# A change to a kernel

A Trainium2 kernel in raw Bass. Each change is traced through the code before it is run; then its result is given, and at the end why.

## The inputs

From the reference program:

~~~python
D_MODEL = 2048
BATCH = 1
SEQ = 256
DEPTH = 2
D_MIX = D_MODEL
RET_HEADS = 4
RET_DIM = D_MIX // 4
RET_HEAD_DIM = RET_DIM // RET_HEADS
RET_CHUNK = 128
ROPE_BASE = 10000.0
HG_HEADS = 4
HG_DIM = D_MIX // 4
HG_HEAD_DIM = HG_DIM // HG_HEADS
HG_CHUNK = 64
M_DIM = D_MIX - RET_DIM - HG_DIM
M_HEAD_DIM = 64
M_HEADS = M_DIM // M_HEAD_DIM
M_GROUPS = 2
M_STATE = 128
M_CONV = 4
M_CHUNK = 128
M_CONV_DIM = M_DIM + 2 * M_GROUPS * M_STATE
D_FF = 4 * D_MODEL
DEEPNORM_ALPHA = (2 * DEPTH) ** 0.25
DEEPNORM_BETA = (8 * DEPTH) ** -0.25
LN_EPS = 1e-5
RMS_EPS = 1e-6
N_ADA = 6
IN_SPLITS = (RET_DIM, RET_DIM, RET_DIM, RET_DIM,
             HG_DIM, HG_DIM, HG_DIM, HG_DIM,
             M_DIM, M_CONV_DIM, M_HEADS)
IN_COLS = 4 * RET_DIM + 4 * HG_DIM + M_DIM + M_CONV_DIM + M_HEADS
kernel_name = "hymba_style_ret_hgrn2_ssd_deepnorm_adaln"
_drawn_inputs = setup_inputs
def setup_inputs(seed: int = 0) -> dict:
    key = jax.random.key(seed)
    ks = jax.random.split(key, 20)
    f32 = jnp.float32
    nrm = lambda k, shp, s: jax.random.normal(k, shp, f32) * s
    dt0 = jnp.exp(jax.random.uniform(ks[12], (DEPTH, M_HEADS), f32, math.log(1e-3), math.log(1e-1)))
    return {
        "x": nrm(ks[0], (BATCH, SEQ, D_MODEL), 1.0),
        "c": nrm(ks[1], (BATCH, D_MODEL), 1.0),
        "positions": jnp.tile(jnp.arange(SEQ, dtype=jnp.int32)[None], (BATCH, 1)),
        "lb_logits": nrm(ks[2], (DEPTH, HG_DIM), 0.1),
        "w_in": nrm(ks[3], (DEPTH, D_MODEL, IN_COLS), D_MODEL ** -0.5),
        "w_out": nrm(ks[4], (DEPTH, D_MIX, D_MODEL), D_MIX ** -0.5 * DEEPNORM_BETA),
        "w_ada": nrm(ks[5], (DEPTH, D_MODEL, N_ADA * D_MODEL), 0.3 * D_MODEL ** -0.5),
        "b_ada": nrm(ks[6], (DEPTH, N_ADA * D_MODEL), 0.02),
        "ln_g": 1.0 + nrm(ks[7], (DEPTH, 2, D_MODEL), 0.02),
        "ln_b": nrm(ks[8], (DEPTH, 2, D_MODEL), 0.02),
        "hg_norm_w": 1.0 + nrm(ks[9], (DEPTH, HG_DIM), 0.02),
        "m_conv_w": nrm(ks[10], (DEPTH, M_CONV, M_CONV_DIM), M_CONV ** -0.5),
        "m_conv_b": nrm(ks[11], (DEPTH, M_CONV_DIM), 0.02),
        "m_dt_bias": dt0 + jnp.log(-jnp.expm1(-dt0)),
        "m_a_log": jnp.log(jax.random.uniform(ks[13], (DEPTH, M_HEADS), f32, 1.0, 16.0)),
        "m_d": 1.0 + nrm(ks[14], (DEPTH, M_HEADS), 0.02),
        "m_norm_w": 1.0 + nrm(ks[15], (DEPTH, M_DIM), 0.02),
        "w1": nrm(ks[16], (DEPTH, D_MODEL, D_FF), D_MODEL ** -0.5),
        "w2": nrm(ks[17], (DEPTH, D_FF, D_MODEL), D_FF ** -0.5 * DEEPNORM_BETA),
    }
def setup_inputs(seed=0):
    import zlib
    import numpy as np
    out = dict(_drawn_inputs(seed))
    spreads = {}
    factors = {'lb_logits': 5.962, 'hg_norm_w': 8.0, 'm_conv_b': 5.687, 'm_d': 8.0, 'm_norm_w': 7.327}
    for name, (base, spread) in spreads.items():
        noise = np.random.default_rng([zlib.crc32(name.encode()), seed]).standard_normal(out[name].shape)
        drawn = base * np.exp(spread * noise) if base else spread * noise
        out[name] = __import__('jax').numpy.asarray(drawn.astype(out[name].dtype))
    for name, factor in factors.items():
        out[name] = (out[name] * factor).astype(out[name].dtype)
    return out
~~~

## The kernel

This version passes the check below. Parts that the changes do not touch are left out, as marked.

~~~python
import math
from contextlib import ExitStack
import numpy as np
import concourse.bass as bass
from concourse import mybir
ALU = mybir.AluOpType
ACT = mybir.ActivationFunctionType
AX = mybir.AxisListType
F32 = mybir.dt.float32
F32R = mybir.dt.float32r
BF16 = mybir.dt.bfloat16
I32 = mybir.dt.int32
ds = bass.ds
P = 128
D = 2048
SEQ = 256
DEPTH = 2
KT = D // P
DFF = 4 * D
# ... lines 20 to 26 stand in the diff
NUNIT = NPASS * KT
FF0 = 9
TAIL, LAST_TAIL = 4, 6
H_AT = {0: 0, 1: 1, 2: 2, 4: 3, 6: 4, 8: 5, 10: 6, 12: 7}
# ... lines 31 to 33 left out
ALPHA = (2 * DEPTH) ** 0.25
# ... lines 35 to 50 stand in the diff
C1 = 6.28125
# ... lines 52 to 54 left out
K_ID, K_TRI, K_DG = 0, 128, 128 + 384
K_KEEP = K_DG + 1024
K_ML = K_KEEP
K_LM, K_FREQ = K_ML + 9 * 128, K_ML + 9 * 128 + 1024
K_ALL = K_FREQ + 64
T_C, T_HGW, T_CB, T_MNW, T_CW, T_LB, T_LNG, T_LNB = 192, 208, 216, 240, 256, 352, 360, 408
def constants():
# ... lines 62 to 81 left out
    expo = np.linspace(0.0, 1.0, 64, dtype=np.float32)
# ... lines 83 to 89 stand in the diff
            size = int(np.prod(shape[1:])) * (2 if dt == BF16 else 4)
            if at is None:
                at = place["at"]
                place["at"] += (size + 31) // 32 * 32
            t = nc.alloc_sbuf_tensor_at(name, shape, dt, offset=at)
            return t
# ... lines 96 to 101 stand in the diff
        T2h = sb("T2h", [P, KT, SEQ], F32R)
# ... lines 103 to 105 left out
        RAW = sb("RAW", [P, RAW_SLOTS, UW])
# ... lines 107 to 109 left out
        ACC = sb("ACC", [P, UW])
        K = sb("K", [P, K_KEEP])
        MLR = sb("MLR", [P, 9 * P], F32R)
        LM = sb("LM", [P, 8 * P], BF16)
        COS = sb("COS", [P, 2, 64])
        SIN = sb("SIN", [P, 2, 64])
        PT = sb("PT", [P, 456])
        ADA = sb("ADA", [P, DEPTH * 96])
        CT = sb("CT", [P, KT])
# ... lines 119 to 123 left out
        SC = sb("SC", [P, 2, KT])
        SH = sb("SH", [P, 2, KT])
# ... lines 126 to 142 left out
        SSQ = sb("SSQ", [P, 8])
        DTC = sb("DTC", [P, 2, 2, 16])
# ... lines 145 to 152 left out
        def W(name, kb, shape, dt=F32):
            return sb(name, shape, dt, at=w_at + kb * KB)
# ... lines 155 to 193 left out
        TX = W("TX", 0, [P, 4, SEQ])
# ... lines 195 to 198 left out
        GB = W("GB", 16, [P, D])
# ... lines 200 to 207 stand in the diff
        FREQ = W("FREQ", 12, [P, 64])
        POSI = sb("POSI", [P, 2], I32, at=w_at + 13 * KB)
        POSF = W("POSF", 14, [P, 2])
        ANG = W("ANG", 16, [P, 2, 64])
        RND = W("RND", 17, [P, 2, 64])
        S2 = W("S2", 18, [P, 2, 64])
        E16 = W("E16", 19, [P, KT])
        LX = W("LX", 20, [P, 8])
        LMX = W("LMX", 21, [P, 4])
        AL = W("AL", 22, [16, DEPTH])
        PS = ctx.enter_context(nc.psum_tensor("PS", [P, 8, 512], F32))
        PB = [PS[:, i, :] for i in range(8)]
        class Signal:
            def __init__(self, name, per=0, first=0):
                self.sem = ctx.enter_context(nc.semaphore(name))
# ... lines 223 to 250 stand in the diff
        rs_in = Signal("rs_in", 5)
# ... lines 252 to 261 left out
        hg_lo = Signal("hg_lo", 1)
# ... lines 263 to 321 left out
        pro_in = Signal("pro_in")
        pro_x = Signal("pro_x")
        pro_T = Signal("pro_T")
        pro_pt = Signal("pro_pt")
        pro_act = Signal("pro_act")
        pro_c = Signal("pro_c")
        pro_cT = Signal("pro_cT")
        pro_k = Signal("pro_k")
        pro_lm = Signal("pro_lm")
        pro_dve = Signal("pro_dve")
# ... lines 332 to 340 left out
        w_in_r = w_in.rearrange("l k n -> (l k) n")
        w_out_r = w_out.rearrange("l k n -> (l k) n")
        w_ada_r = w_ada.rearrange("l k n -> (l k) n")
# ... lines 344 to 350 left out
        ones = K[:, K_TRI + P:K_TRI + P + 1]
# ... lines 352 to 366 left out
        def work(p, b):
            return PB[4 * (1 - p % 2) + b]
        def split_unit(g, m):
            return m < 2 * KT and (g > 0 or m >= KT)
        def ff_pass(g, m):
            if split_unit(g, m):
                return 10 + m // 8
# ... lines 374 to 383 stand in the diff
            return (a - 64) % ADR_SLOTS
# ... lines 385 to 395 stand in the diff
            before = sum(u <= n for u in BY_POOL[layer])
            if by_pool(layer, n):
                return lo_pool.sem, lo_pool.at(layer, before)
            return lo_done.sem, lo_done.at(layer, n + 1 - before)
# ... lines 400 to 406 stand in the diff
            return width(n // KT) if n < FF0 * KT else UW
# ... lines 408 to 411 left out
        def _(sp):
            def ada_load(a):
                q, k = divmod(a, 16)
                if a >= 64 + ADR_SLOTS:
                    sp.wait_ge(ada_mac.sem, ada_added(a - ADR_SLOTS))
                row, col = ADA_SEQ[q] // 12 * D + k * P, ADA_SEQ[q] % 12 * UW
                sp.dma_start(ADR[:, adr_slot(a), :], w_ada_r[row:row + P, col:col + UW]
# ... lines 419 to 443 stand in the diff
                            src = w_out_r[ds(layer * D + OUT_ORDER[kt] * P, P), (p - 7) * UW:(p - 6) * UW]
# ... lines 445 to 461 left out
            for i in range(8):
                r, ch = divmod(i, 4)
                sp.wait_ge(x_out.sem, i + 1)
                cols = slice(ch * 512, (ch + 1) * 512)
                sp.dma_start(out_r[:, r, cols], X[:, r, cols]).then_inc(out_done.sem, 16)
            sp.wait_ge(out_done.sem, 16 * 8)
        @block.gpsimd
        def _(pool):
            link = Order(pool, order["pool"])
            pool.memset(EPS[:, :], LN_EPS)
# ... lines 472 to 485 stand in the diff
                    pool.wait_ge(gated.sem, gated.at(layer, k + b + 1))
                    xc = X[:, r, col:col + 512]
                    pool.tensor_tensor(xc, xc, Y4[:, b, :], ALU.add).then_inc(x_add.sem, 1)
# ... lines 489 to 546 left out
        def _(act):
# ... lines 548 to 565 left out
            for dst, src in ((CS[:, :], c.rearrange("b (t p) -> (b t) p", p=P)), (K[:, 0:P], consts[:, 0:P])):
# ... lines 567 to 572 stand in the diff
                act.dma_start(dst, src, allow_slow_non_contiguous=True).then_inc(pro_in.sem, 16)
            act.wait_ge(pro_T.sem, 1)
# ... lines 575 to 585 stand in the diff
                act.wait_ge(unit_done.sem, unit_done.at(layer, n + 1) - W_SLOTS)
                act.activation(WH[:, wh_slot(layer, n), 0:w], RAW[:, k, 0:w], ACT.Copy).then_inc(hi_done.sem, 1)
            def t_out(tt_, src, k, dst, hi_sig, scale, bias):
                for j in range(2):
# ... lines 590 to 593 left out
                    act.activation(dst[:, j, :], cols, ACT.Identity, bias=b, scale=s).then_inc(hi_sig.sem, 1)
            def h_tiles(layer, s, b):
                if b == 0:
                    act.wait_ge(cols_set.sem, cols_set.at(layer, s + 1))
                if b == 0:
                    act.wait_ge(xT_first.sem, xT_first.at(layer, s + 1))
                for j in range(2):
                    if b or j:
                        act.wait_ge(xT.sem, xT.at(layer, 8 * s + b + 1))
                    kt = 2 * b + j
                    cols = x_bank(layer, s, kt)[:, j * SEQ:(j + 1) * SEQ]
                    bias, scale = SH[:, s, kt:kt + 1], SC[:, s, kt:kt + 1]
# ... lines 606 to 611 stand in the diff
                act.wait_ge(t2_T.sem, t2_T.at(layer, which))
# ... lines 613 to 633 left out
            def layer_norm(layer, s, n):
# ... lines 635 to 641 left out
                if 2 * layer + s + 1 < 2 * DEPTH:
# ... lines 643 to 649 stand in the diff
# ... lines 650 to 673 left out
            def conv_tap3(layer, p, src, dst, first, count):
                act.wait_ge(set_free.sem, set_free.at(layer, p + 1))
                for j in range(count):
                    t = first + j
                    act.activation(dst[:, j, :], src[:, j, :], ACT.Identity, bias=cCB[:, t:t + 1],
                                   scale=cCW[:, 3, t:t + 1]).then_inc(cv_in.sem, 1)
            def hg_out(layer, i, p):
# ... lines 681 to 683 left out
                act.activation(LF[:, t, h * P:(h + 1) * P], o, ACT.Copy)
# ... lines 685 to 717 stand in the diff
# ... lines 718 to 842 left out
        def _(dve):
            link = Order(dve, order["dve"])
            tt, ts, stt = dve.tensor_tensor, dve.tensor_scalar, dve.scalar_tensor_tensor
            def ada_mul(a):
                q, k = divmod(a, 16)
# ... lines 848 to 854 stand in the diff
                    ins = stt(ACC[:, :], w, CT[:, k:k + 1], ACC[:, :], ALU.mult, ALU.add)
                ins.then_inc(ada_mac.sem, 1)
            def ada_out(sum_count, col, bank_ap):
                dve.wait_ge(ada_sum.sem, sum_count)
# ... lines 859 to 865 stand in the diff
                    ins = stt(gb, work(p, 2 + h)[:, :], 1.0, gb, ALU.add, ALU.add)
                ins.then_inc(ada_cols.sem, 1)
            def conditioning_out(q, p, b):
# ... lines 869 to 882 stand in the diff
                dve.tensor_copy(cMNW[:, :], PT[:, ds(layer * 8 + T_MNW, 8)])
                dve.tensor_copy(cCW[:, :, :], PT[:, ds(layer * 48 + T_CW, 48)])
                dve.tensor_copy(cLB[:, :], LBT[:, ds(layer * 4, 4)])
                dve.tensor_copy(cOML[:, :], OML[:, ds(layer * 4, 4)])
                dve.tensor_copy(cMD[:, :], MD[:, ds(layer * 16, 16)])
                dve.tensor_copy(cDTB[:, :], DTB[:, ds(layer, 1)])
                dve.tensor_copy(cNA[:, :], NA[:, ds(layer, 1)])
            def tables():
# ... lines 891 to 904 left out
                ts(ANG[:, :, :], ANG[:, :, :], 3.1415925, -3.1415925, ALU.min, ALU.max).then_inc(pro_dve.sem, 1)
            def tables_end():
                dve.wait_ge(pro_act.sem, 5)
                ts(NA[:, :], AL[:, :], -1.0, None, ALU.mult)
                link(tt(LMX[:, :], LX[:, 0:4], LX[:, 4:8], ALU.add))
                link(dve.reciprocal(LMX[:, :], LMX[:, :]))
                dve.memset(LBT[:, 0:4], 0.0)
                link(tt(LBT[:, 4:8], LX[:, 4:8], LMX[:, :], ALU.mult))
# ... lines 913 to 944 stand in the diff
                tt(WL[:, k, 0:w], RAW[:, k, 0:w], WH[:, wh_slot(layer, n), 0:w].bitcast(F32),
                   ALU.subtract).then_inc(lo_done.sem, 1)
# ... lines 947 to 949 left out
            def h_lo(layer, s, b):
                for kt in (2 * b, 2 * b + 1):
                    t_lo(TX, hT_tx, hT_tx.at(layer, 16 * s + kt + 1), kt, HTh[:, kt, :], HTl[:, kt, :], hT_ready)
# ... lines 953 to 1094 left out
            def sub_layer_cols(layer, s):
                a0, li = layer * 96 + 48 * s, 2 * layer + s - 1
                dve.wait_ge(ada_cols.sem, cols_at(layer, 3 + 6 * s))
                sc, sh, shift = SC[:, s, :], SH[:, s, :], ADA[:, ds(a0, 16)]
                if li < 0:
                    ts(sc, ADA[:, ds(a0 + 16, 16)], 1.0, None, ALU.add)
                    dve.tensor_copy(sh, shift).then_inc(cols_set.sem, 1)
                else:
                    link(ts(sc, ADA[:, ds(a0 + 16, 16)], 1.0, None, ALU.add))
                    link(tt(sh, sc, PT[:, T_LNB + 16 * li:T_LNB + 16 * li + 16], ALU.mult))
                    tt(sh, sh, shift, ALU.add)
                    tt(sc, sc, PT[:, T_LNG + 16 * li:T_LNG + 16 * li + 16], ALU.mult).then_inc(cols_set.sem, 1)
# ... lines 1107 to 1116 left out
            def hg_mask(layer, i, p):
# ... lines 1118 to 1124 left out
                    dve.wait_ge(hg_o.sem, hg_o.at(layer, i))
# ... lines 1126 to 1144 stand in the diff
                            lo_split(layer, n + AHEAD)
# ... lines 1146 to 1149 left out
                        if at == (8, 11):
                            sub_layer_cols(layer, 1)
# ... lines 1152 to 1161 stand in the diff
                                ts(fh, fh, cOML[:, h:h + 1], cLB[:, h:h + 1], ALU.mult, ALU.add
# ... lines 1163 to 1169 stand in the diff
                            ins.then_inc(hg_lo.sem, 1)
# ... lines 1171 to 1348 left out
        def _(pe):
            mm, tr = pe.matmul, pe.transpose
            def ada_sums(mac_count, bank_ap):
                pe.wait_ge(ada_mac.sem, mac_count)
                for i in range(8):
                    ins = mm(bank_ap[:, i:i + 1], ACC[:, i * P:(i + 1) * P], ones, start=True, stop=True)
                ins.then_inc(ada_sum.sem, 1)
            def gate_sums(mac_count, p):
                pe.wait_ge(ada_mac.sem, mac_count)
                for h in range(2):
                    ins = mm(work(p, 2 + h)[:, :], ones_all, ACC[:, h * 512:(h + 1) * 512], start=True, stop=True)
# ... lines 1360 to 1373 stand in the diff
            for j, rows in enumerate((P, P, 104, 96)):
# ... lines 1375 to 1377 left out
            def x_transpose(layer, s, b):
                if b >= 4:
                    pe.wait_ge(hT_tx.sem, hT_tx.at(layer, 16 * s + 2 * (b - 4) + 2))
                if b == 3 and (layer or s):
                    pe.wait_ge(hT_tx.sem, hT_tx.at(layer, 16 * s + 2))
                pe.wait_ge(x_ready.sem, x_ready.at(layer, 6 * s + (2 if b == 0 else 4 if b < 4 else 6)) - 6)
                for j in range(2):
                    for r in range(2):
                        kt = 2 * b + j
                        ins = tr(x_bank(layer, s, kt)[:, j * SEQ + r * P:j * SEQ + (r + 1) * P],
                                 X[:, r, kt * P:(kt + 1) * P], ident)
# ... lines 1389 to 1411 stand in the diff
                for i, (a, w) in enumerate(((HTh, WH), (HTh, WL), (HTl, WH))):
                    if i == 0:
                        pe.wait_ge(hT_hi.sem, hT_hi.at(layer, 16 * s + kt + 1))
                    if i == 2:
                        pe.wait_ge(hT_ready.sem, hT_ready.at(layer, 16 * s + kt + 1))
                    for j in range(8):
                        dst = bank(p, j // 2)[:, (j % 2) * SEQ:(j % 2 + 1) * SEQ]
                        ins = mm(dst, w[:, slot[w is WL], j * P:(j + 1) * P], a[:, kt, :],
                                 start=first and i == 0 and j % 2 == 0, stop=last and i == 2, skip_group_check=True)
                ins.then_inc(unit_done.sem, 1)
# ... lines 1422 to 1513 left out
            def rows_to_t2(src, bank_of, n):
                for j in range(n):
                    for r in range(2):
# ... lines 1517 to 1526 stand in the diff
                    if p == 3:
                        pe.wait_ge(hg_ms.sem, hg_ms.at(layer, 4))
                        pe.wait_ge(hg_sx.sem, hg_sx.at(layer, 2))
                    if p == 4:
# ... lines 1531 to 1540 left out
                        pe.wait_ge(t2_hi.sem, t2_hi.at(layer, 16))
# ... lines 1542 to 1552 stand in the diff
                                    ins = tr(work(1, t)[:, h * P:(h + 1) * P], E[:, 2 * h + t, :], ident)
                            ins.then_inc(hg_logT.sem, 1)
                        if p in (2, 3) and kt in HG_X:
                            i = (p - 2) * 4 + HG_X.index(kt)
                            if i == 0:
                                pe.wait_ge(hg_lo.sem, hg_lo.at(layer, 1))
# ... lines 1559 to 1686 left out
                for g in range(GROUPS):
                    for m in range(4 * KT):
# ... lines 1689 to 1720 left out
                        if n in ADA_DUE[layer]:
# ... lines 1722 to 1727 left out
                            else:
# ... lines 1729 to 1735 stand in the diff
                mm(work(15, ch)[:, :], ident, LNB[:, ch * 512:(ch + 1) * 512], start=True, stop=False)
# ... lines 1737 to 1742 left out
def kernel(**inputs):
# ... lines 1744 to 1747 left out
    arrays, args = {}, []
    for name in _INS + ["consts"]:
# ... lines 1750 to 1755 stand in the diff
    return r.results[0]["out_0"]
~~~

## The check

Each version is built for the chip and then run in the instruction-level simulator with its race detector on. The run must end, and the outputs must be finite and agree with the reference within bounds. A version can fail by a data race, a semaphore race, a deadlock, NaN or inf, wrong values, a read of memory that it has not written, or a refusal by the build. The simulator fills memory that was never written with NaN and refuses most reads of bytes that still belong to an earlier tile. The race detector takes semaphore waits and drains, with what follows from them, as order. Queue order serves between TensorE's matmuls and transposes, except in the row-tile case below; on another engine it does not order a compute instruction's write after an earlier compute instruction's read, whatever the distance. It also counts as data races, when nothing orders them, two engines on one PSUM bank and 32-partition quadrant, reads included; two matmuls from different row tiles of one tiling mode into one bank and quadrant; and two Pool instructions in which different Q7 cores both read or both write the same 16 partitions, the cores being counted from each operand's start partition. A wait on an engine's compute instruction covers its earlier compute instructions. Most reads of SBUF or PSUM bytes last written under another tensor's name are refused, padding included.

## Change 1, to the kernel above

~~~diff
--- before.py
+++ after.py
@@ -20,7 +20,16 @@
 IN_COLS = 6672
 UW = 1024
 RAW_SLOTS, W_SLOTS, ADR_SLOTS = 9, 6, 3
-PRO_SLOTS = 16
+PRO_SLOTS = 4
+FIRST = [[(1, 1), (0, 0), (0, 1), (1, 0)] if 1 <= b <= 4 else [(0, 0), (0, 1), (1, 0), (1, 1)] for b in range(8)]
+FIRST_TILES = [(b, 2 * b + j, which) for b in range(8) for j, which in FIRST[b]]
+BY_TENSOR = [4 * b for b in range(1, 5)]
+BY_VECTOR = [i for i in range(32) if i not in BY_TENSOR]
+FIRST_UNITS = [[(0, 2 * b), (0, 2 * b + 1)] + ([(1, 2 * b - 8), (1, 2 * b - 7)] if b >= 4 else []) for b in range(8)]
+FIRST_ORDER = [u for units in FIRST_UNITS for u in units]
+EARLY = len(FIRST_ORDER)
+PASS0_END = FIRST_ORDER.index((0, 15)) + 1
+PRE = {1: 8, 3: 9, 4: 10, 8: 12, 9: 13, 11: 14, 15: 15}
 AHEAD = 4
 ADA_LAG = 5
 NPASS = 25
@@ -35,16 +44,17 @@
 LN_EPS, RMS_EPS = 1e-5, 1e-6
 ADA_SEQ = [0, 1, 2, 3, 6, 7, 8, 9, 4, 5, 10, 11, 12, 13, 14, 15, 18, 19, 20, 21, 16, 17, 22, 23]
 ADA_POS = {q: s for s, q in enumerate(ADA_SEQ)}
-ADA_PLAN = [[(6, 0, 18), (7, 19, 34), (8, 35, 50), (9, 75, 92), (4, 93, 106), (5, 107, 134),
+ADA_PLAN = [[(6, 24, 35), (7, 36, 50), (8, 51, 92), (9, 93, 106), (4, 107, 125), (5, 126, 140),
              (10, 144, 172), (11, 173, 195), (12, 196, 220), (13, 221, 248), (14, 249, 266),
              (15, 267, 292), (18, 293, 315), (19, 316, 340), (20, 341, 364), (21, 365, 392)],
             [(16, 80, 106), (17, 107, 134), (22, 144, 172), (23, 173, 195)]]
+SPARSE = [51, 54, 57, 60, 63, 67, 71, 75, 78, 80, 82, 84, 85, 87, 89, 91]
 ADA_AT = [{}, {}]
 ADA_DUE = [{due: q for q, _, due in plan} for plan in ADA_PLAN]
 for plan, at_ in zip(ADA_PLAN, ADA_AT):
     for q_, n0, due in plan:
         for k_ in range(16):
-            at_.setdefault(n0 + k_ * (due - n0) // 16, []).append(16 * ADA_POS[q_] + k_)
+            at_.setdefault(SPARSE[k_] if q_ == 8 else n0 + k_ * (due - n0) // 16, []).append(16 * ADA_POS[q_] + k_)
 COL0 = [2048, 3072, 5120, 6144, 0, 1024, 4096]
 OUT_ORDER = [4, 5, 6, 7, 0, 1, 2, 3] + list(range(8, 16))
 TWO_PI = 2 * math.pi
@@ -83,7 +93,7 @@
     k[:, K_FREQ:K_FREQ + 64] = np.float32(1.0) / (np.float32(10000.0) ** expo)
     return k
 def hybrid_trunk(nc, x, c, positions, lb_logits, w_in, w_out, w_ada, b_ada, ln_g, ln_b, hg_norm_w,
-                 m_conv_w, m_conv_b, m_dt_bias, m_a_log, m_d, m_norm_w, w1, w2, consts, out):
+                 m_conv_w, m_conv_b, m_dt_bias, m_a_log, m_d, m_norm_w, w1, w2, consts, ada_first, x_turned, out):
     with ExitStack() as ctx:
         place = {"at": (nc.sbuf_base + 63) // 64 * 64}
         def sb(name, shape, dt=F32, at=None):
@@ -96,6 +106,7 @@
         base = place["at"]
         X = sb("X", [P, 2, D])
         DIAG = sb("DIAG", [P, P], at=place["at"])
+        XT = sb("XT", [P, KT, 2, SEQ], at=place["at"])
         HT = sb("HT", [P, KT, 2, SEQ], F32R)
         HTh, HTl = HT[:, :, 0, :], HT[:, :, 1, :]
         t2h_at = place["at"]
@@ -200,8 +211,8 @@
         LNB = W("LNB", 24, [P, D])
         Y4 = W("Y4", 0, [P, 4, 512])
         FS, SQ = Y4[:, 0:2, :], Y4[:, 2:4, :]
-        PACC = [[ACC, W("ACC2", 24, [P, UW])], [W("ACC3", 28, [P, UW]), W("ACC4", 4, [P, UW])]]
-        RAW2 = sb("RAW2", [P, PRO_SLOTS - RAW_SLOTS, UW], at=t2h_at)
+        FT = sb("FT", [P, PRO_SLOTS, D], at=t2h_at)
+        CROW = W("CROW", 24, [P, D])
         ST = W("ST", 0, [P, 4, P])
         CS = W("CS", 3, [KT, P])
         LMs = W("LMs", 8, [P, 1024])
@@ -223,28 +234,35 @@
                 self.per, self.first = per, first
             def at(self, layer, count):
                 return self.first + layer * self.per + count
-        raw_in = [Signal(f"raw_in{i}", 0, 16 * 64 // PRO_SLOTS) for i in range(RAW_SLOTS)]
-        raw2_in = [Signal(f"raw2_in{i}") for i in range(PRO_SLOTS - RAW_SLOTS)]
+        raw_in = [Signal(f"raw_in{i}") for i in range(RAW_SLOTS)]
+        pro_tile = [Signal(f"pro_tile{i}") for i in range(PRO_SLOTS)]
+        pro_crow = Signal("pro_crow")
+        pro_silu = Signal("pro_silu")
+        pro_xt = Signal("pro_xt")
+        pro_ct = Signal("pro_ct")
+        pro_dot = Signal("pro_dot")
+        pro_pe = Signal("pro_pe")
+        pro_cols = Signal("pro_cols")
         hi_done = Signal("hi_done", NUNIT)
         lo_done = Signal("lo_done", NUNIT - len(BY_POOL[0]))
         lo_pool = Signal("lo_pool", len(BY_POOL[0]))
         unit_done = Signal("unit_done", NUNIT, W_SLOTS)
         set_free = Signal("set_free", 7)
         ada_in = [Signal(f"ada_in{i}") for i in range(ADR_SLOTS)]
-        ada_mac = Signal("ada_mac", 192, 64 + 2)
-        ada_sum = Signal("ada_sum", 12, 4)
-        ada_cols = Signal("ada_cols", 12, 4)
+        ada_mac = Signal("ada_mac")
+        ada_sum = Signal("ada_sum")
+        ada_cols = Signal("ada_cols")
         ada_total = Signal("ada_total")
         tail = Signal("tail", 6)
         x_ready = Signal("x_ready", 12, 6)
         x_res = Signal("x_res", 2)
         x_out = Signal("x_out")
-        xT = Signal("xT", 16)
-        xT_first = Signal("xT_first", 2)
+        xT = Signal("xT", 16, -8)
+        xT_first = Signal("xT_first", 2, -1)
         hT_hi = Signal("hT_hi", 32)
         hT_tx = Signal("hT_tx", 32)
         hT_ready = Signal("hT_ready", 32)
-        cols_set = Signal("cols_set", 2)
+        cols_set = Signal("cols_set", 2, -1)
         t2_T = Signal("t2_T", 3)
         t2_hi = Signal("t2_hi", 16)
         t2_ready = Signal("t2_ready", 16)
@@ -374,10 +392,16 @@
             return FF0 if m < KT else 12 + m // KT
         def ff_sums(layer, g, a):
             return ff_sum.at(layer, 8 * g - 4 + 2 * (a + 1))
+        def pre(layer, kt):
+            return (1, kt if layer else PRE[kt])
         def is_gate(q):
             return q % 12 // 2 in (2, 5)
+        def summed(q):
+            return ADA_POS[q] + 1 - 4
+        def blocks_of(q):
+            return 16 * summed(q)
         def cols_at(layer, q):
-            return ADA_POS[12 * layer + q] + 1
+            return summed(12 * layer + q)
         def x_bank(layer, s, kt):
             return work(s * FF0, 3 if kt == 1 and (layer or s) else kt // 2 % 4)
         def adr_slot(a):
@@ -385,11 +409,11 @@
         def ada_arrived(a):
             return ada_in[adr_slot(a)].sem, 16 * ((a - 64) // ADR_SLOTS + 1)
         def ada_added(a):
-            return a + 1 + 2
-        def pro_slot(a):
-            i = a % PRO_SLOTS
-            return (RAW[:, i, :], raw_in[i].sem) if i < RAW_SLOTS else (RAW2[:, i - RAW_SLOTS, :],
-                                                                        raw2_in[i - RAW_SLOTS].sem)
+            return a + 1 - 64
+        def tile_used(i):
+            if i in BY_TENSOR:
+                return pro_pe.sem, BY_TENSOR.index(i) + 1
+            return pro_dot.sem, BY_VECTOR.index(i) + 1
         def by_pool(layer, n):
             return n in BY_POOL[layer]
         def lo_ready(layer, n):
@@ -400,7 +424,7 @@
         def raw_slot(layer, n):
             return (layer * NUNIT + n) % RAW_SLOTS
         def raw_landed(layer, n):
-            return raw_in[0].first + 16 * ((layer * NUNIT + n) // RAW_SLOTS + 1)
+            return 16 * ((layer * NUNIT + n) // RAW_SLOTS + 1)
         def wh_slot(layer, n):
             return (layer * NUNIT + n) % W_SLOTS
         def unit_width(n):
@@ -419,25 +443,33 @@
                              ).then_inc(ada_in[adr_slot(a)].sem, 16)
             def raw_load(layer, n, src):
                 slot = raw_slot(layer, n)
-                if layer == 0 and n < RAW_SLOTS:
-                    sp.wait_ge(ada_mac.sem, 2 + 64 - PRO_SLOTS + n + 1)
-                else:
+                if layer or n >= RAW_SLOTS:
                     sp.wait_ge(unit_done.sem, unit_done.at(layer, n + 1) - RAW_SLOTS)
                 if len(src.shape) == 3:
                     dst = RAW[:, slot, :].rearrange("p (t n) -> p t n", t=2)
                 else:
                     dst = RAW[:, slot, 0:src.shape[1]]
                 sp.dma_start(dst, src).then_inc(raw_in[slot].sem, 16)
-            for a in range(64):
-                if a >= PRO_SLOTS:
-                    sp.wait_ge(ada_mac.sem, a - PRO_SLOTS + 3)
-                dst, arrived = pro_slot(a)
-                sp.dma_start(dst, w_ada_r[(a % 16) * P:(a % 16 + 1) * P, (a // 16) * UW:(a // 16 + 1) * UW]
-                             ).then_inc(arrived, 16)
+            sp.dma_start(CROW[:, :], c.squeeze(0).partition_broadcast(P)).then_inc(pro_crow.sem, 16)
+            n = 0
+            for b in range(8):
+                for i in range(4 * b, 4 * b + 4):
+                    if i >= PRO_SLOTS:
+                        sp.wait_ge(*tile_used(i - PRO_SLOTS))
+                    sp.dma_start(FT[:, i % PRO_SLOTS, :], ada_first[i]).then_inc(pro_tile[i % PRO_SLOTS].sem, 16)
+                    if i % 8 == 0:
+                        t0 = i // 2
+                        sp.dma_start(XT[:, t0:t0 + 4, 1, :], x_turned[t0 * P:(t0 + 4) * P, :].rearrange(
+                            "(t p) n -> p t n", p=P)).then_inc(pro_xt.sem, 16)
+                for p, kt in FIRST_UNITS[b]:
+                    raw_load(0, n, w_in_r[kt * P:(kt + 1) * P, COL0[p]:COL0[p] + UW])
+                    n += 1
             for layer in range(DEPTH):
                 for p in range(FF0):
                     for kt in range(KT):
                         n = p * KT + kt
+                        if layer == 0 and n < EARLY:
+                            continue
                         if p < 7:
                             src = w_in_r[ds(layer * D + kt * P, P), COL0[p]:COL0[p] + width(p)]
                         else:
@@ -472,14 +504,15 @@
             pool.memset(RV[:, :], 1.0)
             pool.memset(RR[:, :], 1.0).then_inc(unit_done.sem, W_SLOTS)
             pool.memset(IDLE[:, :], 0.0)
-            pool.memset(SSQ[:, :], 1.0).then_inc(ada_mac.sem, 2)
+            pool.memset(SSQ[:, :], 1.0)
+            pool.wait_ge(pro_dot.sem, 14)
+            for dst, src in ((LMs[:, :], consts[:, K_LM:K_LM + 1024]), (MLR[:, :], consts[:, K_ML:K_LM]),
+                             (K[:, K_DG:], consts[:, K_DG:K_KEEP])):
+                pool.dma_start(dst, src).then_inc(pro_k.sem, 16)
+            pool.wait_ge(pro_dot.sem, len(BY_VECTOR))
             pool.dma_start(X[:, :, :], x_r).then_inc(pro_x.sem, 16)
             pool.wait_ge(pro_x.sem, 16)
             pool.memset(NMR[:, :], 0.0).then_inc(x_ready.sem, 6)
-            pool.wait_ge(ada_mac.sem, 64 + 2)
-            for dst, src in ((LMs[:, :], consts[:, K_LM:K_LM + 1024]), (MLR[:, :], consts[:, K_ML:K_LM]),
-                             (K[:, K_DG:], consts[:, K_DG:K_KEEP])):
-                pool.dma_start(dst, src).then_inc(pro_k.sem, 16)
             def add_y(layer, k, half):
                 for b in range(4):
                     r, col = b // 2, half * UW + (b % 2) * 512
@@ -567,6 +600,8 @@
                 act.dma_start(dst, src).then_inc(pro_c.sem, 16)
             for dst, src in first:
                 act.dma_start(dst, src).then_inc(pro_st.sem, 16)
+            act.wait_ge(pro_crow.sem, 16)
+            act.activation(CROW[:, :], CROW[:, :], ACT.Silu).then_inc(pro_silu.sem, 1)
             act.wait_ge(pro_cT.sem, 1)
             act.activation(E16[:, :], PB[0][:, 0:KT], ACT.Exp, scale=-1.0).then_inc(pro_act.sem, 1)
             for dst, src in loads:
@@ -575,11 +610,6 @@
             act.activation(PT[:, :], PB[1][:, 0:456], ACT.Copy).then_inc(pro_pt.sem, 1)
             act.wait_ge(pro_in.sem, 16 * 6)
             act.activation(AL[:, :], AL[:, :], ACT.Exp).then_inc(pro_act.sem, 1)
-            act.wait_ge(pro_dve.sem, 1)
-            act.activation(LX[:, :], LX[:, :], ACT.Exp).then_inc(pro_act.sem, 1)
-            act.wait_ge(pro_dve.sem, 2)
-            act.activation(SIN[:, :, :], ANG[:, :, :], ACT.Sin).then_inc(pro_act.sem, 1)
-            act.activation(S2[:, :, :], ANG[:, :, :], ACT.Sin, scale=0.5).then_inc(pro_act.sem, 1)
             def hi_split(layer, n):
                 w, k = unit_width(n), raw_slot(layer, n)
                 act.wait_ge(raw_in[k].sem, raw_landed(layer, n))
@@ -606,6 +636,16 @@
                     act.activation(HTh[:, kt, :], cols, ACT.Identity, bias=bias, scale=scale).then_inc(hT_hi.sem, 1)
                     if kt >= 4:
                         act.wait_ge(hT_ready.sem, hT_ready.at(layer, 16 * s + kt - 3))
+                    act.activation(TX[:, kt % 4, :], cols, ACT.Identity, bias=bias, scale=scale
+                                   ).then_inc(hT_tx.sem, 1)
+            def first_tiles(b):
+                act.wait_ge(pro_cols.sem, b + 1)
+                act.wait_ge(pro_xt.sem, 16 * (b // 2 + 1))
+                for kt in (2 * b, 2 * b + 1):
+                    cols, bias, scale = XT[:, kt, 1, :], SH[:, 0, kt:kt + 1], SC[:, 0, kt:kt + 1]
+                    act.activation(HTh[:, kt, :], cols, ACT.Identity, bias=bias, scale=scale).then_inc(hT_hi.sem, 1)
+                    if kt >= 4:
+                        act.wait_ge(hT_ready.sem, hT_ready.at(0, kt - 3))
                     act.activation(TX[:, kt % 4, :], cols, ACT.Identity, bias=bias, scale=scale
                                    ).then_inc(hT_tx.sem, 1)
             def t2_chunk(layer, which, p, banks, kt0, count0, weights=None):
@@ -643,7 +683,7 @@
                     h_tiles(layer + s, 1 - s, 0)
                 next_split(layer, n + 1)
             def evacuate(layer, p):
-                act.wait_ge(unit_done.sem, unit_done.at(layer, KT * (p + 1)))
+                act.wait_ge(unit_done.sem, unit_done.at(layer, KT * (p + 1) if layer or p else PASS0_END))
                 halves = [(r, h) for r in range(2) for h in range(2)]
                 if p == 0:
                     act.activation(QT[:, 0:2, :], bank(0, 0)[:, :], ACT.Copy)
@@ -685,33 +725,45 @@
                 act.activation(HJ[:, :], o, ACT.Square, accum_out=SSQ[:, t * 4 + h:t * 4 + h + 1]
                                ).then_inc(hg_oe.sem, 1)
             act.activation(ACT_IDLE[:, :], PT[:, 0:1], ACT.Identity)
-            for n in range(2):
-                hi_split(0, n)
-            h_tiles(0, 0, 0)
-            for n in range(2, W_SLOTS):
+            n = 0
+            for b in range(8):
+                first_tiles(b)
+                for _ in FIRST_UNITS[b]:
+                    hi_split(0, n)
+                    n += 1
+                if b == 1:
+                    act.wait_ge(pro_dve.sem, 1)
+                    act.activation(LX[:, :], LX[:, :], ACT.Exp).then_inc(pro_act.sem, 1)
+                    act.wait_ge(pro_dve.sem, 2)
+                    act.activation(SIN[:, :, :], ANG[:, :, :], ACT.Sin).then_inc(pro_act.sem, 1)
+                    act.activation(S2[:, :, :], ANG[:, :, :], ACT.Sin, scale=0.5).then_inc(pro_act.sem, 1)
+            for n in range(EARLY, EARLY + AHEAD):
                 hi_split(0, n)
             for layer in range(DEPTH):
                 for p in range(FF0):
                     for kt in range(KT):
                         n = p * KT + kt
+                        if layer == 0 and n < EARLY:
+                            continue
                         if W_SLOTS <= n + AHEAD < FF0 * KT + 2:
                             hi_split(layer, n + AHEAD)
                         at = (p, kt)
                         if p == 0 and kt % 2 == 0 and kt < 14:
                             h_tiles(layer, 0, kt // 2 + 1)
-                        if at == (1, 3) and layer == 0:
+                        if at == (1, 15) and layer == 0:
+                            act.wait_ge(pro_x.sem, 16)
                             for r in range(2):
                                 act.activation(X[:, r, :], X[:, r, :], ACT.Copy, scale=ALPHA)
                         if at == (8, 6):
                             scale_ln(layer, 0)
-                        if at == (1, 1) and layer == 0:
+                        if at == pre(layer, 1) and layer == 0:
                             act.wait_ge(pro_lm.sem, 1)
-                        if kt == 1 and 1 <= p <= 7:
+                        if at == pre(layer, 1) or kt == 1 and 2 <= p <= 7:
                             evacuate(layer, p - 1)
-                        if at == (1, 4):
+                        if at == pre(layer, 4):
                             act.wait_ge(hg_f.sem, hg_f.at(layer, 4))
                             act.activation(E[:, :, :], EQ[:, :, :], ACT.Ln).then_inc(hg_lnf.sem, 1)
-                        if at == (1, 9):
+                        if at == pre(layer, 9):
                             act.wait_ge(hg_logT.sem, hg_logT.at(layer, 1))
                             act.activation(LFh[:, 0, :], work(1, 0)[:, :], ACT.Copy)
                             act.activation(LFh[:, 1, :], work(1, 1)[:, :], ACT.Copy).then_inc(hg_log.sem, 1)
@@ -848,7 +900,7 @@
                 w = ADR[:, adr_slot(a), :]
                 dve.wait_ge(*ada_arrived(a))
                 if k == 0:
-                    dve.wait_ge(ada_sum.sem, q)
+                    dve.wait_ge(ada_sum.sem, q - 4)
                     ins = ts(ACC[:, :], w, CT[:, 0:1], None, ALU.mult)
                 else:
                     dve.wait_ge(ada_mac.sem, ada_added(a - 1))
@@ -859,7 +911,7 @@
                 tt(ADA[:, ds(col, 8)], bank_ap[:, 0:8], PT[:, ds(col, 8)], ALU.add).then_inc(ada_cols.sem, 1)
             def gate_out(q, p):
                 layer, s, half = q // 12, q % 12 // 6, q % 2
-                dve.wait_ge(ada_sum.sem, ADA_POS[q] + 1)
+                dve.wait_ge(ada_sum.sem, summed(q))
                 dve.wait_ge(gb_in[half].sem, gb_in[half].at(layer, 16 * (s + 1)))
                 for h in range(2):
                     gb = GB[:, half * UW + h * 512:half * UW + (h + 1) * 512]
@@ -869,14 +921,14 @@
                 if is_gate(q):
                     gate_out(q, p)
                 elif q in turned:
-                    dve.wait_ge(ada_sum.sem, ADA_POS[q] + 1)
+                    dve.wait_ge(ada_sum.sem, summed(q))
                     at = 4 * (1 - p % 2) + 2
                     dve.tensor_reduce(TOTAL[:, :], PS[:, at:at + 2, :].rearrange("p b (i k) -> p (b i) k", k=P), AX.X,
                                       ALU.add).then_inc(ada_total.sem, 1)
                     dve.wait_ge(ada_total.sem, turned.index(q) + 1)
                     tt(ADA[:, ds(q * 8, 8)], TOTAL[:, :], PT[:, ds(q * 8, 8)], ALU.add).then_inc(ada_cols.sem, 1)
                 else:
-                    ada_out(ADA_POS[q] + 1, q * 8, work(p, b))
+                    ada_out(summed(q), q * 8, work(p, b))
             def layer_cols(layer):
                 dve.tensor_copy(cHGW[:, :], PT[:, ds(layer * 4 + T_HGW, 4)])
                 dve.tensor_copy(cCB[:, :], PT[:, ds(layer * 12 + T_CB, 12)])
@@ -913,32 +965,6 @@
                 ts(OML[:, :], LBT[:, :], -1.0, 1.0, ALU.mult, ALU.add)
                 link(tt(S2[:, :, :], S2[:, :, :], S2[:, :, :], ALU.mult))
                 link(ts(COS[:, :, :], S2[:, :, :], -2.0, 1.0, ALU.mult, ALU.add))
-            dve.wait_ge(pro_act.sem, 1)
-            link(ts(E16[:, :], E16[:, :], 1.0, None, ALU.add))
-            link(dve.reciprocal(E16[:, :], E16[:, :]))
-            link(tt(CT[:, :], E16[:, :], PB[0][:, 0:KT], ALU.mult))
-            for a in range(64):
-                if a == 32:
-                    tables()
-                if a == 16:
-                    dve.wait_ge(pro_pt.sem, 1)
-                if a == 40:
-                    tables_end()
-                    layer_cols(0)
-                block_, arrived = pro_slot(a)
-                chains = 2 if a < 48 else 1
-                acc, k = PACC[a // 16 % 2][a % chains], a % 16
-                dve.wait_ge(arrived, 16 * (a // PRO_SLOTS + 1))
-                if k < chains:
-                    if a >= 32:
-                        dve.wait_ge(ada_sum.sem, a // 16 - 1)
-                    ins = ts(acc[:, :], block_, CT[:, k:k + 1], None, ALU.mult)
-                else:
-                    dve.wait_ge(ada_mac.sem, a + 3 - chains)
-                    ins = stt(acc[:, :], block_, CT[:, k:k + 1], acc[:, :], ALU.mult, ALU.add)
-                ins.then_inc(ada_mac.sem, 1)
-                if a >= 16 and a % 16 == 8:
-                    ada_out(a // 16, (a // 16 - 1) * 8, PB[3])
             def lo_split(layer, n):
                 w, k = unit_width(n), raw_slot(layer, n)
                 dve.wait_ge(hi_done.sem, hi_done.at(layer, n + 1))
@@ -1126,19 +1152,59 @@
                 link(tt(MS[:, 0:4, :], MS[:, 0:4, :], MS[:, 4:8, :], ALU.add))
                 link(tt(MS[:, 0:2, :], MS[:, 0:2, :], MS[:, 2:4, :], ALU.add))
                 tt(SM[:, :], MS[:, 0, :], MS[:, 1, :], ALU.add).then_inc(hg_sm.sem, 1)
-            lo_split(0, 0)
+            def dot(i):
+                _, kt, which = FIRST_TILES[i]
+                w = FT[:, i % PRO_SLOTS, :]
+                dve.wait_ge(pro_tile[i % PRO_SLOTS].sem, 16 * (i // PRO_SLOTS + 1))
+                stt(w, w, 1.0, CROW[:, :], ALU.mult, ALU.mult, accum_out=ADA[:, ds(16 * which + kt, 1)]
+                    ).then_inc(pro_dot.sem, 1)
+            def first_cols(b):
+                dve.wait_ge(pro_dot.sem, sum(i < 4 * b + 4 for i in BY_VECTOR))
+                k = 2 * b
+                tt(SH[:, 0, k:k + 2], ADA[:, ds(k, 2)], PT[:, ds(k, 2)], ALU.add)
+                if 4 * b in BY_TENSOR:
+                    stt(SC[:, 0, k:k + 1], ADA[:, ds(16 + k, 1)], 1.0, PT[:, ds(16 + k, 1)], ALU.add, ALU.add)
+                    dve.wait_ge(pro_pe.sem, BY_TENSOR.index(4 * b) + 1)
+                    ins = stt(SC[:, 0, k + 1:k + 2], PB[7][:, b:b + 1], 1.0, PT[:, ds(17 + k, 1)], ALU.add, ALU.add)
+                else:
+                    ins = stt(SC[:, 0, k:k + 2], ADA[:, ds(16 + k, 2)], 1.0, PT[:, ds(16 + k, 2)], ALU.add, ALU.add)
+                ins.then_inc(pro_cols.sem, 1)
+            dve.wait_ge(pro_silu.sem, 1)
+            n = 0
+            for b in range(8):
+                for i in range(4 * b, 4 * b + 4):
+                    if i in BY_VECTOR:
+                        dot(i)
+                    if i == 0:
+                        dve.wait_ge(pro_act.sem, 1)
+                        link(ts(E16[:, :], E16[:, :], 1.0, None, ALU.add))
+                        link(dve.reciprocal(E16[:, :], E16[:, :]))
+                        tt(CT[:, :], E16[:, :], PB[0][:, 0:KT], ALU.mult).then_inc(pro_ct.sem, 1)
+                if b == 0:
+                    dve.wait_ge(pro_pt.sem, 1)
+                first_cols(b)
+                for _ in FIRST_UNITS[b]:
+                    lo_split(0, n)
+                    n += 1
+                h_lo(0, 0, b)
+                if b == 1:
+                    tables()
+                if b == 2:
+                    tables_end()
+                    layer_cols(0)
+                if b == 7:
+                    dve.wait_ge(pro_k.sem, 16 * 3)
+                    dve.tensor_copy(LM[:, :], LMs[:, :]).then_inc(pro_lm.sem, 1)
+            for n in range(EARLY, EARLY + AHEAD):
+                lo_split(0, n)
             ada_out(4, 24, PB[3])
-            sub_layer_cols(0, 0)
-            for n in range(1, 4):
-                lo_split(0, n)
-            h_lo(0, 0, 0)
-            for n in range(4, W_SLOTS):
-                lo_split(0, n)
             for layer in range(DEPTH):
                 for p in range(FF0):
                     for kt in range(KT):
                         n = p * KT + kt
                         at = (p, kt)
+                        if layer == 0 and n < EARLY:
+                            continue
                         if p in (2, 3) and kt in HG_M:
                             hg_mask(layer, (p - 2) * 4 + HG_M.index(kt), p)
                         if (layer or n + AHEAD >= W_SLOTS) and n + AHEAD < FF0 * KT + 2:
@@ -1152,10 +1218,7 @@
                         if n - 2 in ADA_DUE[layer]:
                             q = ADA_DUE[layer][n - 2]
                             conditioning_out(q, p, ada_bank(n - 2))
-                        if at == (0, 12) and layer == 0:
-                            dve.wait_ge(pro_k.sem, 16 * 3)
-                            dve.tensor_copy(LM[:, :], LMs[:, :]).then_inc(pro_lm.sem, 1)
-                        if at == (1, 3):
+                        if at == pre(layer, 3):
                             dve.wait_ge(set_free.sem, set_free.at(layer, 1))
                             for h in range(4):
                                 fh = EQ[:, 2 * h:2 * h + 2, :]
@@ -1163,7 +1226,7 @@
                                    ).then_inc(hg_f.sem, 1)
                             dve.wait_ge(hg_f.sem, hg_f.at(layer, 4))
                             ts(KTt[:, :, :], EQ[:, :, :], -1.0, 1.0, ALU.mult, ALU.add).then_inc(hg_k.sem, 1)
-                        if at == (1, 11):
+                        if at == pre(layer, 11):
                             dve.wait_ge(hg_log.sem, hg_log.at(layer, 1))
                             for t in range(2):
                                 ins = tt(LFl[:, t, :], work(1, t)[:, :], LFh[:, t, :].bitcast(F32), ALU.subtract)
@@ -1360,14 +1423,14 @@
                 ins.then_inc(ada_sum.sem, 1)
             def conditioning_sums(q, p, b):
                 if is_gate(q):
-                    gate_sums(16 * (ADA_POS[q] + 1) + 2, p)
+                    gate_sums(blocks_of(q), p)
                 elif q in turned:
-                    pe.wait_ge(ada_mac.sem, 16 * (ADA_POS[q] + 1) + 2)
+                    pe.wait_ge(ada_mac.sem, blocks_of(q))
                     for i in range(8):
                         ins = tr(work(p, 2 + i // 4)[:, i % 4 * P:(i % 4 + 1) * P], ACC[:, i * P:(i + 1) * P], ident)
                     ins.then_inc(ada_sum.sem, 1)
                 else:
-                    ada_sums(16 * (ADA_POS[q] + 1) + 2, work(p, b))
+                    ada_sums(blocks_of(q), work(p, b))
             pe.wait_ge(pro_c.sem, 16 * 2)
             tr(PB[0][:, 0:KT], CS[:, :], ident[0:KT, 0:KT]).then_inc(pro_cT.sem, 1)
             pe.wait_ge(pro_st.sem, 16 * 10)
@@ -1389,23 +1452,13 @@
                     if b == 0 and j == 0:
                         ins.then_inc(xT_first.sem, 1)
                 ins.then_inc(xT.sem, 1)
-            for q in range(4):
-                if q:
-                    pe.wait_ge(ada_cols.sem, q)
-                else:
-                    pe.wait_ge(pro_in.sem, 16 * 6)
-                if q == 3:
-                    pe.wait_ge(ada_mac.sem, 60 + 2)
-                    for b in range(4):
-                        x_transpose(0, 0, b)
-                pe.wait_ge(ada_mac.sem, 16 * (q + 1) + 2)
-                for i in range(8):
-                    cols = slice(i * P, (i + 1) * P)
-                    even, odd = PACC[q % 2]
-                    ins = mm(PB[3][:, i:i + 1], even[:, cols], ones, start=True, stop=q == 3)
-                    if q < 3:
-                        ins = mm(PB[3][:, i:i + 1], odd[:, cols], ones, start=False, stop=True)
-                ins.then_inc(ada_sum.sem, 1)
+            def first_dot(b):
+                i = 4 * b
+                pe.wait_ge(pro_tile[i % PRO_SLOTS].sem, 16 * (i // PRO_SLOTS + 1))
+                for k in range(KT):
+                    ins = mm(PB[7][:, b:b + 1], FT[:, i % PRO_SLOTS, k * P:(k + 1) * P], CT[:, k:k + 1], start=k == 0,
+                             stop=k == KT - 1)
+                ins.then_inc(pro_pe.sem, 1)
             def first_unit(layer, s, n, p, kt, first, last):
                 pe.wait_ge(*lo_ready(layer, n))
                 slot = (wh_slot(layer, n), raw_slot(layer, n))
@@ -1517,10 +1570,21 @@
                         ins = tr(bank_of(j // 2)[:, (j % 2) * SEQ + r * P:(j % 2) * SEQ + (r + 1) * P],
                                  src[:, r, j * P:(j + 1) * P], ident)
                 ins.then_inc(t2_T.sem, 1)
+            pe.wait_ge(pro_ct.sem, 1)
+            n = 0
+            for b in range(8):
+                if 4 * (b + 1) in BY_TENSOR:
+                    first_dot(b + 1)
+                for p, kt in FIRST_UNITS[b]:
+                    if p == 0:
+                        first_unit(0, 0, n, 0, kt, kt == 0, kt == KT - 1)
+                    else:
+                        unit(0, n, n, 1, kt, (HTh, HTl), "rows", kt == 0, False)
+                    n += 1
             for layer in range(DEPTH):
                 for p in range(FF0):
                     kind = "bc" if p == 3 else "cols" if p in (0, 2) else "rows"
-                    if p == 1:
+                    if p == 1 and layer:
                         pe.wait_ge(hT_tx.sem, hT_tx.at(layer, 16))
                     if p >= 2:
                         pe.wait_ge(set_free.sem, set_free.at(layer, p - 1))
@@ -1542,11 +1606,13 @@
                     for kt in range(KT):
                         n = p * KT + kt
                         at = (p, kt)
+                        if layer == 0 and n < EARLY:
+                            continue
                         if n - 3 in ADA_DUE[layer]:
-                            pe.wait_ge(ada_cols.sem, ADA_POS[ADA_DUE[layer][n - 3]] + 1)
-                        if p == 0 and kt in H_AT and (layer or H_AT[kt] >= 4):
+                            pe.wait_ge(ada_cols.sem, summed(ADA_DUE[layer][n - 3]))
+                        if p == 0 and kt in H_AT:
                             x_transpose(layer, 0, H_AT[kt])
-                        if at == (1, 8):
+                        if at == pre(layer, 8):
                             pe.wait_ge(hg_lnf.sem, hg_lnf.at(layer, 1))
                             for h in range(4):
                                 for t in range(2):
@@ -1729,7 +1795,7 @@
                                 pe.wait_ge(gated.sem, gated.at(layer, g * 8 + 12))
                             conditioning_sums(ADA_DUE[layer][n], p, 3)
                         if n - 3 in ADA_DUE[layer]:
-                            pe.wait_ge(ada_cols.sem, ADA_POS[ADA_DUE[layer][n - 3]] + 1)
+                            pe.wait_ge(ada_cols.sem, summed(ADA_DUE[layer][n - 3]))
             pe.wait_ge(ln_gb_in.sem, ln_gb_in.at(DEPTH - 1, 64))
             pe.wait_ge(gated.sem, gated.at(DEPTH - 1, 36))
             for ch in range(4):
@@ -1750,6 +1816,15 @@
         a = constants() if name == "consts" else np.ascontiguousarray(inputs[name])
         arrays[f"in_{name}"] = a
         args.append(nc.dram_tensor(f"in_{name}", a.shape, mybir.dt.from_np(a.dtype), kind="ExternalInput").ap())
+    rows = np.ascontiguousarray(inputs["w_ada"][0, :, 0:2 * D])
+    tiles = []
+    for _, kt, which in FIRST_TILES:
+        w = rows[:, which * D + kt * P:which * D + (kt + 1) * P]
+        tiles.append(w.reshape(KT, P, P).transpose(1, 0, 2).reshape(P, D) if len(tiles) in BY_TENSOR else w.T)
+    laid = {"ada_first": np.ascontiguousarray(np.stack(tiles)), "x_turned": np.ascontiguousarray(inputs["x"][0].T)}
+    for name, a in laid.items():
+        arrays[f"in_{name}"] = a
+        args.append(nc.dram_tensor(f"in_{name}", a.shape, mybir.dt.from_np(a.dtype), kind="ExternalInput").ap())
     args.append(nc.dram_tensor("out_0", (1, SEQ, D), F32, kind="ExternalOutput").ap())
     hybrid_trunk(nc, *args)
     r = _run(nc, [arrays], core_ids=[0])
~~~

### Trace

1. Hunks in order.
- Constants: PRO_SLOTS 16 to 4; FIRST_TILES (32), BY_TENSOR [4, 8, 12, 16], FIRST_ORDER, EARLY, PRE; new ADA_PLAN and SPARSE.
- Signature: ada_first and x_turned.
- Buffers: XT over HT's bytes, FT over T2h onward, CROW at work offset 24 KiB; PACC and RAW2 go.
- Signals: pro_* added; raw_in, ada_mac, ada_sum, ada_cols now start at 0; xT, xT_first, cols_set get negative firsts.
- Helpers: pre, summed, blocks_of, tile_used.
- SP: the 64 w_ada loads become 32 tiles, 4 XT loads and interleaved raw loads.
- Pool: the ada_mac increment of 2 goes; constant and X loads wait on pro_dot.
- ACT: Silu on CROW, first_tiles, moved table activations, first EARLY units skipped in the loop.
- DVE: the 64-block loop goes; dot and first_cols arrive; `ada_out(4, 24, PB[3])` stays as an unmarked line while sub_layer_cols(0, 0) goes.
- PE: the four prologue sums go; first_dot into PB[7]; early units of passes 0 and 1.
- Host: lays out tiles and transposed x.

2. The unit counts. FIRST_UNITS for b = 0..3 holds 2 each, 8 in all; b = 4..7 holds 4 each, 16 in all. EARLY = 24. For b = 7 the list begins at index 20, so (0, 15) is index 21 and PASS0_END = 22. The loop resumes at n = 24, which is (1, 8). PRE[1] = 8 puts evacuate(0, 0) there, waiting for unit_done of 22 units. The SP, ACT, DVE and PE loops all skip n < 24, so the numbering agrees.

3. Tile slots. Tile 4 reuses slot 0 after tile_used(0), pro_dot >= 1. Tile 8 waits tile_used(4), pro_pe >= 1. Tile 31 waits tile_used(27): BY_VECTOR.index(27) = 27 - 4 = 23, so pro_dot >= 24. Each wait names the consumer of the same slot. Tile i is awaited at 16 * (i // 4 + 1), so tile 31 at 128. Each slot has one load in flight, so its count is unambiguous.

4. Is XT over HT refused or overwritten? XT[:, kt, 1, :] is written by DMA and read by ACT under the name XT. HTh takes the other half of each kt. The HTl write on DVE goes through t_lo with hT_tx, which ACT raises on its second read of XT. PE then reads bytes last written as HT, so neither the name nor the overwrite is a fault.

5. Does CROW outlive its reads? Silu runs in place after pro_crow 16; DVE waits pro_silu 1. The last reader is dot(31), ahead of h_lo(0, 0, 7) on DVE. ACT's evacuate needs unit_done of 22 units, and those need hT_ready from that h_lo, which covers the dots. The work area is not rewritten under CROW by that path.

6. Signals with negative first values. Layer 0 no longer runs x_transpose with s = 0. xT.at(0, 8 + 1) = 1, xT_first.at(0, 2) = 1 and cols_set.at(0, 2) = 1, so the first s = 1 increment meets each. Layer 1 with s = 0 gives cols_set.at(1, 1) = 2, matching the second sub_layer_cols call.

7. The new zero base of ada_mac, ada_sum and ada_cols. ada_added(64) = 1; summed(6) = ADA_POS[6] + 1 - 4 = 1; blocks_of(6) = 16. For k = 0, ada_mul waits `ada_sum.sem, q - 4`, so the first block waits for 0. These fit a sequence in which the first increment of ada_sum belongs to block column 6.

8. PE's remaining increments of ada_sum: ada_sums, gate_sums and the turned branch, through conditioning_sums. The prologue loop that raised it four times is removed. The first conditioning sum is due at n = 35 (plan entry (6, 24, 35)) and waits `ada_mac.sem` at blocks_of(6) = 16.

9. The increments of ada_mac: Pool's `.then_inc(ada_mac.sem, 2)` is gone and DVE's 64-trip loop is gone. ada_mul's `ins.then_inc(ada_mac.sem, 1)` on DVE is what remains printed. Its calls follow ADA_AT, whose first layer 0 key is 24, the resumed loop. The call line itself is left out, but ada_mul lies in the DVE block, and the loop is the place with n.

10. Now the unmarked line. DVE runs b = 0..7, then lo_split for n = 24..27, then `ada_out(4, 24, PB[3])`, then `for layer in range(DEPTH)`. The helper begins `dve.wait_ge(ada_sum.sem, sum_count)` with sum_count = 4. Can ada_sum be 4 there? It would need the sums for q = 6, 7, 8 and 9, hence ada_mac = 64, hence 64 ada_mul instructions that lie after this wait on DVE's in-order stream. The Trainium skill's architecture page gives each engine its own instruction stream, joined only by semaphores, so nothing later on DVE can raise the count. ada_sum is 0 and stays 0.

11. How far do the others get? PE finishes its 24 early units, then proceeds with what was split ahead: n = 24..27. For n = 28 the split needs the DVE main loop or Pool. At the latest PE stops at the n = 35 sum, with ada_mac at 0. ACT stops at hg_f, which DVE raises at pre(0, 3). SP waits on ada_mac. No engine frees DVE.

12. PB[7] in the prologue. first_cols(1) reads PB[7] on DVE after pro_pe 1. PE issues first_dot(2) at its b = 1, after units 0 and 1, which wait for h_lo(0), and after tile 8, whose load waits pro_pe 1. Does any of these follow first_cols(1)? None printed does. So DVE's read of column 1 and PE's write of column 2 share a bank with no printed order. The skill's PSUM page keys collisions by bank and quadrant, not address. This is a possible conflict, dependent on how the detector weighs it.

13. pro_xt: the waits are 16, 32, 48 and 64 on one semaphore, and the second XT load waits on pro_pe, not on ACT. The DMA page warns that two DMAs in flight can share a count. Much tile traffic lies between the two loads, so this too is only a possible complaint.

14. Weighing. Steps 12 and 13 are weak spots that could be reported as a data or semaphore race. Step 10 closes on every schedule: the leftover ada_out waits for four sums that its own engine must first feed. The forecast is a run that stops with DVE on ada_sum >= 4 and the other engines queued behind it.

Verdict before the run: it deadlocks (chance of passing: 3 in 100).

### Result

The version failed with a data race.

~~~text
RaceCondition: Single-core race (core 0)
READ(PT_65) without proper synchronization with prior op WRITE(PT_65) which is Activation instruction #21, but this READ is only synchronized with Activation instructions through #0.
Prior Instruction I-2721 : ACT Activation wait:S[pro_T]>=1 out=[dt.float32@PT_65_set:[[456, 128], [1, 456]]] in=[dt.float32@PS_set+512:[[4096, 128], [1, 456]], 0, 1, 0] func=ActivationFunctionType.Copy  update:S[pro_pt]++1
Current Instruction I-2724 : ACT Activation out=[dt.float32@ACT_IDLE_97_set:[[1, 128], [1, 1]]] in=[dt.float32@PT_65_set:[[456, 128], [1, 1]], 0, 1, 0] func=ActivationFunctionType.Identity 
~~~

## Trying a fix

The message pairs two ACT instructions: I-2721, the copy of PB[1] into PT that raises pro_pt, and I-2724, the ACT_IDLE read of PT, synchronized only through #0. Before the change ACT waited for pro_dve between them, and DVE had waited for pro_pt. Moving those waits into b == 1 left the read first. ACT needs its own pro_pt wait there; earlier would stall the AL work. Missing order also stands elsewhere. The leftover ada_out wants ada_sum 4, which its own later ada_mul calls must feed. PE's first_dot(2) writes PB[7] unordered against DVE's first_cols(1) read. The XT loads at i = 8 and 16 raise pro_xt with no SP wait on pro_xt for the increments that ACT's waits for 16 and 32 count; that wait is added as a precaution.

~~~diff
--- before.py
+++ after.py
@@ -460,4 +460,5 @@
                     if i % 8 == 0:
                         t0 = i // 2
+                        sp.wait_ge(pro_xt.sem, 16 * (i // 8))
                         sp.dma_start(XT[:, t0:t0 + 4, 1, :], x_turned[t0 * P:(t0 + 4) * P, :].rearrange(
                             "(t p) n -> p t n", p=P)).then_inc(pro_xt.sem, 16)
@@ -725,4 +726,5 @@
                 act.activation(HJ[:, :], o, ACT.Square, accum_out=SSQ[:, t * 4 + h:t * 4 + h + 1]
                                ).then_inc(hg_oe.sem, 1)
+            act.wait_ge(pro_pt.sem, 1)
             act.activation(ACT_IDLE[:, :], PT[:, 0:1], ACT.Identity)
             n = 0
@@ -1198,5 +1200,4 @@
             for n in range(EARLY, EARLY + AHEAD):
                 lo_split(0, n)
-            ada_out(4, 24, PB[3])
             for layer in range(DEPTH):
                 for p in range(FF0):
@@ -1455,4 +1456,5 @@
             def first_dot(b):
                 i = 4 * b
+                pe.wait_ge(pro_cols.sem, b)
                 pe.wait_ge(pro_tile[i % PRO_SLOTS].sem, 16 * (i // PRO_SLOTS + 1))
                 for k in range(KT):
~~~

The pro_pt wait is already met by ACT's own copy, so it only orders the read. Dropping ada_out removes a wait for sums no longer made. first_dot(b) waits for first_cols(b - 1), which needs only earlier tiles and the earlier pro_pe, so no cycle arises. SP waits for each XT load before the next, whose landing needs no engine. The main risk is a further fault in left-out lines that the early stop hid, such as work-area reuse or ADA timing. Chance of passing: 66 in 100.

The patched version failed with a data race.

~~~text
PsumBankConflict: PSUM bank conflict (core 0): PE WRITE(PS) and the earlier Activation READ(PS) both use PSUM bank 0, partitions 0-31, and nothing orders them: the earlier instruction is Activation instruction #98 and engine PE is only synchronized with Activation instructions through #96. Two engines may not access one 2048-byte PSUM bank within the same 32-partition quadrant at the same time, reads included and whether or not their bytes overlap (here partitions 0-127 on Activation and 0-127 on PE): the bank is one single-ported RAM per partition and the hardware does not arbitrate. On trn2 the NEFF runs to completion and NRT reports TRAINIUM_NC_ERROR_TYPE_PSUM_COLLISION (NRT_EXEC_COMPLETED_WITH_ERR, code 1004), a colliding read can return corrupted data and a colliding Activation or DVE write is mostly dropped; measured for every pairing of a PE write, an Activation read or write and a DVE read or write in one block, clean across quadrants and across banks. Order the two with a semaphore wait, or put them on different banks. (neuron-cc's scheduler fences such pairs, in a pass conc
~~~

### A second try, on top of the first

The run shows the PT fault gone and another that it hid. PE writes bank 0, synchronized with ACT through #96, while ACT's read #98 is unordered. The read is likely the LFh copy of work(1, 0), which is PB[0]. PRE moved it from (1, 9) to (1, 13), n = 29. Unit 32, pass 2's first write to PB[0], is split by hi_split at n = 28. That split used to follow the copy and ordered it; now it precedes it. ACT does one hi_split at n = 29 between them, which fits #96 to #98. DVE has the same slip: its LFl reads moved from (1, 11) to (1, 14), behind lo_split(0, 32). PE needs hg_lo before pass 2. DVE raises it after its reads and after waiting for hg_log, so one wait covers both engines.

~~~diff
--- before.py
+++ after.py
@@ -1589,4 +1589,6 @@
                     if p == 1 and layer:
                         pe.wait_ge(hT_tx.sem, hT_tx.at(layer, 16))
+                    if p == 2:
+                        pe.wait_ge(hg_lo.sem, hg_lo.at(layer, 1))
                     if p >= 2:
                         pe.wait_ge(set_free.sem, set_free.at(layer, p - 1))
~~~

hg_lo stands behind both LFh copies and both LFl reads, so pass 2 cannot write PB[0] or PB[1] early. PE has issued the logT transposes at (1, 12) before it waits. The splits of units 33 and 34 need only units 27 and 28 done, so ACT and DVE reach n = 29 and n = 30 without pass 2. In layer 1 the wait was already met in order. The moved conditioning sums, first at n = 35, depend on left-out lines and remain the chief risk. Chance of passing: 70 in 100.

The patched version passed the check.

The pass confirms the second try's `hg_lo` order, though the patched version was not run on a chip. The two patches together cure both reported races. PE gives up starting pass 2 before the `LFl` reads end. At b = 1 the `pro_cols` wait is more than PB[7] needs, and no run tested the PB[7] hunk alone. "need only units 27 and 28 done" is false: `act.wait_ge(raw_in[k].sem, raw_landed(layer, n))` also holds each split. "needs only earlier tiles and the earlier pro_pe" is false too: `first_cols` also stands behind DVE's `pro_pt` wait and, from b = 2 of `first_dot` on, behind an earlier `h_lo`. None of these needs the dot that waits, so no cycle arises.

## Why change 1 failed

In the kernel before the change, DVE's `dve.wait_ge(pro_pt.sem, 1)` came before `tables()`, whose end raises `pro_dve`, and ACT waited for that before ACT_IDLE.

The second fault falls under the check's bank rule: two engines on one PSUM bank and quadrant need an order, reads included. Queue order on ACT did not help once the copies followed the split.

Chip effect of the PT read is unclear. The Trainium skill's VectorE page measures stale same-engine reads on trn2, ScalarE included. It adds that one intervening DVE op removes them; here an Exp intervenes on ScalarE. No printed line reads ACT_IDLE.

The trace in hindsight. The first miss is a place no step visited. Step 1 noted "moved table activations", and no later step asked what the removed ACT waits had covered, so the ACT_IDLE read of PT was silently taken as ordered.

The second miss has the same shape. Steps 1 and 2 named PRE, and step 2 used PRE[1], but none asked which split of a pass 2 unit the later positions in PRE had slipped behind.

Step 10 found a separate fault that holds in the printed code, and the patched version deletes that line. Step 14's forecast and the verdict still named the wrong failure, because the run reports the PT race first. The deadlock would be met later: ACT_IDLE precedes the `first_tiles` loop, which must feed the early units before DVE reaches that call.

Step 12's worry was sound but left as "possible", although the check counts an unordered read and write of one bank as a race. Step 13's `pro_xt` doubt was never reported; the first run stopped earlier and the later ones had the wait, so these runs do not show that the wait was needed. An increment that a wait did not count is safe when ordered after the wait or after the increments it counted; the added SP wait gives the latter directly.

To carry over. When a change moves or removes waits, or moves a read behind a split that releases a later writer, list every access that the old order covered, including through another engine's wait. On an engine other than TensorE, the check takes a semaphore wait or a drain, not queue order, as covering a read of that engine's own earlier write.
